# A change to a kernel

A Trainium2 kernel in raw Bass. Each change is traced through the code before it is run; then its result is given, and at the end why.

## The inputs

From the reference program:

~~~python
D_MODEL = 1024
BATCH = 1
SEQ = 512
DEPTH = 2
N_MIXERS = 2
N_HEADS = 16
HEAD_DIM = D_MODEL // N_HEADS
Q_BLOCK = 128
SGU_CHUNK = 128
SGU_WIDTH = 2 * D_MODEL
SGU_GROUPS = 16
SGU_GROUP_DIM = SGU_WIDTH // SGU_GROUPS
FFN_HIDDEN = ((8 * D_MODEL // 3 + 255) // 256) * 256
N_ATTN_LAYERS = (DEPTH + 1) // 2
N_SGU_LAYERS = DEPTH // 2
NORM_EPS = 1e-6
LN_EPS = 1e-5
kernel_name = "fox_gmlp_interleaved_hybrid"
_drawn_inputs = setup_inputs
def setup_inputs(seed: int = 0) -> dict:
    key = jax.random.key(seed)
    ks = jax.random.split(key, 20)
    f32 = jnp.float32
    D = D_MODEL
    def nrm(k, shape, fan_in):
        return jax.random.normal(k, shape, f32) * (fan_in ** -0.5)
    def gain(k, shape):
        return 1.0 + 0.05 * jax.random.normal(k, shape, f32)
    x = jax.random.normal(ks[0], (BATCH, SEQ, D), f32)
    mixer_norm_w = gain(ks[1], (DEPTH, D))
    attn_w_in = nrm(ks[2], (N_ATTN_LAYERS, D, 3 * D + N_HEADS), D)
    attn_b_f = jax.random.uniform(ks[3], (N_ATTN_LAYERS, N_HEADS), f32, 1.0, 6.0)
    attn_w_out = nrm(ks[4], (N_ATTN_LAYERS, D, D), D)
    sgu_w_in = nrm(ks[5], (N_SGU_LAYERS, D, 2 * SGU_WIDTH), D)
    sgu_ln_g = gain(ks[6], (N_SGU_LAYERS, SGU_WIDTH))
    sgu_ln_b = 0.02 * jax.random.normal(ks[7], (N_SGU_LAYERS, SGU_WIDTH), f32)
    sgu_w_s = nrm(ks[8], (N_SGU_LAYERS, SGU_GROUPS, SGU_CHUNK, SGU_CHUNK), SGU_CHUNK)
    sgu_b_s = 1.0 + 0.1 * jax.random.normal(ks[9], (N_SGU_LAYERS, SGU_GROUPS, SGU_CHUNK), f32)
    sgu_w_out = nrm(ks[10], (N_SGU_LAYERS, SGU_WIDTH, D), SGU_WIDTH)
    ffn_norm_w = gain(ks[11], (DEPTH, D))
    ffn_w_in = nrm(ks[12], (DEPTH, D, 2 * FFN_HIDDEN), D)
    ffn_w_out = nrm(ks[13], (DEPTH, FFN_HIDDEN, D), FFN_HIDDEN)
    final_norm_w = gain(ks[14], (D,))
    return {"x": x, "mixer_norm_w": mixer_norm_w, "attn_w_in": attn_w_in,
            "attn_b_f": attn_b_f, "attn_w_out": attn_w_out, "sgu_w_in": sgu_w_in,
            "sgu_ln_g": sgu_ln_g, "sgu_ln_b": sgu_ln_b, "sgu_w_s": sgu_w_s,
            "sgu_b_s": sgu_b_s, "sgu_w_out": sgu_w_out, "ffn_norm_w": ffn_norm_w,
            "ffn_w_in": ffn_w_in, "ffn_w_out": ffn_w_out, "final_norm_w": final_norm_w}
def setup_inputs(seed=0):
    import zlib
    import numpy as np
    out = dict(_drawn_inputs(seed))
    spreads = {}
    factors = {'sgu_ln_g': 3.29, 'sgu_ln_b': 8.0}
    for name, (base, spread) in spreads.items():
        noise = np.random.default_rng([zlib.crc32(name.encode()), seed]).standard_normal(out[name].shape)
        drawn = base * np.exp(spread * noise) if base else spread * noise
        out[name] = __import__('jax').numpy.asarray(drawn.astype(out[name].dtype))
    for name, factor in factors.items():
        out[name] = (out[name] * factor).astype(out[name].dtype)
    return out
~~~

## The kernel

This version passes the check below. Parts that the changes do not touch are left out, as marked.

~~~python
from contextlib import ExitStack
import concourse.bass as bass
from concourse import mybir
F32 = mybir.dt.float32
F32R = mybir.dt.float32r
ALU = mybir.AluOpType
ACT = mybir.ActivationFunctionType
P = 128
T = 512
D = 1024
KD = D // P
TT = T // P
H = 16
HD = D // H
PAIRS = H // 2
STEPS = 2 * TT
G = 16
GW = 2 * D
# ... lines 19 to 22 left out
KC = 8
NORM_EPS = 1e-6
# ... lines 25 to 28 left out
CHUNK0, TILE0 = {}, {}
_c = _t = 0
for _name, _chunks, _tiles in PHASES:
    CHUNK0[_name], TILE0[_name] = _c, _t
# ... lines 33 to 39 stand in the diff
        self.sem, self.n, self.turn = sem, 0, 0
    def inc(self, ins):
        ins.then_inc(self.sem, 1)
        self.n += 1
        return self.now()
    def now(self):
        return self.turn + self.n
class Loop:
    def __init__(self, eng, first, end, own=()):
        self.eng, self.first, self.end, self.own = eng, first, end, own
# ... lines 50 to 62 left out
def ge(eng, sem, value):
    if not isinstance(value, int) or value > 0:
        eng.wait_ge(sem, value)
# ... lines 66 to 70 left out
def trunk_kernel(nc, x, mixer_norm_w, attn_w_in, attn_b_f, attn_w_out, sgu_w_in, sgu_ln_g, sgu_ln_b,
                 sgu_w_s, sgu_b_s, sgu_w_out, ffn_norm_w, ffn_w_in, ffn_w_out, final_norm_w, out):
    ctx = ExitStack()
    with ctx:
        top = [32 + nc.sbuf_base]
        def at(name, shape, dt, offset):
            return nc.alloc_sbuf_tensor_at(name, shape, dt, offset=offset)
        def place(name, shape, dt=F32):
            size = 4
            for s in shape[1:]:
                size *= s
            t = at(name, shape, dt, top[0])
            top[0] += -(-size // 32) * 32
            return t
        def sem(name):
            return ctx.enter_context(nc.semaphore(name))
        top[0] = -(-top[0] // 32) * 32
        xT = place("xT", [P, KD, T])
        xh_at = top[0]
        xh = place("xh", [P, KD, T], F32R)
        xl_at = top[0]
        xl = place("xl", [P, KD, T], F32R)
# ... lines 93 to 95 left out
        tmp = place("tmp", [P, 4, T])
        rms = place("rms", [P, T])
        sq = place("sq", [P, 2, T])
        sqsum = place("sqsum", [P, T])
        ident = place("ident", [P, P])
        ones = place("ones", [P, P])
        nw = place("nw", [P, 32])
        nw_rows = place("nw_rows", [32, P])
        rcol = place("rcol", [P, TT])
        cols = place("cols", [P, 4, TT])
# ... lines 106 to 117 stand in the diff
        S = place("S", [P, 2, T])
# ... lines 119 to 134 stand in the diff
        rinv = place("rinv", [P, 2, TT])
# ... lines 136 to 145 left out
        wsT = place("wsT", [P, G, P])
        ws = place("ws", [P, G, P])
# ... lines 148 to 156 left out
        bank = [ctx.enter_context(nc.psum_tensor(f"bank{b}", [P, T], F32)) for b in range(8)]
        dense = bank[0:4]
        ps_s = bank[4:6]
# ... lines 160 to 165 stand in the diff
        c_stored = sem("c_stored")
# ... lines 167 to 172 left out
        w_used = sem("w_used")
        wf_hi = sem("wf_hi")
# ... lines 175 to 180 stand in the diff
        x_done = sem("x_done")
        xh_done = sem("xh_done")
        xl_done = sem("xl_done")
# ... lines 184 to 198 stand in the diff
        e_done = sem("e_done")
# ... lines 200 to 205 left out
        ol_done = sem("ol_done")
# ... lines 207 to 211 left out
        ws_turned = sem("ws_turned")
        ws_ready = sem("ws_ready")
# ... lines 214 to 229 left out
        dve_step = sem("dve_step")
        pool_step = sem("pool_step")
        passed = {e.engine: sem(f"passed{n}") for n, e in enumerate((nc.scalar, nc.vector, nc.gpsimd))}
        w_view = {
            "v": attn_w_in[0].rearrange("(k p) n -> p k n", p=P),
            "qk": attn_w_in[0].rearrange("(k p) n -> p k n", p=P),
            "ao": attn_w_out[0].rearrange("(k p) n -> p k n", p=P),
            "in0": ffn_w_in[0].rearrange("(k p) n -> p k n", p=P),
            "out0": ffn_w_out[0].rearrange("(k p) n -> p k n", p=P),
# ... lines 239 to 248 left out
        def _(sp):
# ... lines 250 to 257 left out
            def whole(phase, slot, n, col, k0=0, ks=KC):
                h = ks // 2
                load(slot, n, [(raw[:, slot, 0:h, :], w_view[phase][:, k0:k0 + h, bass.ds(col, CW)]),
                               (raw[:, slot, h:ks, :], w_view[phase][:, k0 + h:k0 + ks, bass.ds(col, CW)])])
# ... lines 262 to 269 stand in the diff
                                              (raw[:, slot, :, P:CW], w[:, :, bass.ds(p * P + D, P)])])
# ... lines 271 to 281 left out
            with Loop(sp, 0, PAIRS // 2 - 1) as i:
# ... lines 283 to 290 stand in the diff
                    for b in range(2):
                        whole(phase, b, i * 2 + (n0 + b), i * (2 * CW) + (col0 + b * CW))
                return body
# ... lines 294 to 298 left out
            def deep(phase, cuts):
# ... lines 300 to 307 left out
                return body
# ... lines 309 to 317 stand in the diff
                                 (sbc, sgu_b_s.rearrange("l g t -> l (g t)")[:, bass.ds(c * CW, CW)])):
                    sp.dma_start(dst[:, slot, :], src.partition_broadcast(P)).then_inc(ln_loaded[slot], 16)
# ... lines 320 to 334 left out
        def _(pool):
            step = Count(pool_step)
            nc.gpsimd.memset(ones[:, :], 1.0).then_inc(consts, 1)
# ... lines 338 to 354 stand in the diff
                pool.wait_ge(sq_done, r + 1)
                ge(pool, sq_added, r)
# ... lines 357 to 363 stand in the diff
                with Loop(pool, 0, KF // 2) as i:
# ... lines 365 to 373 stand in the diff
            pool.wait_ge(ws_loaded, 16)
            nc.gpsimd.affine_select(out=ws[:, :, :], in_=ws[:, :, :], compare_op=ALU.is_ge, fill=0.0, base=0,
                                    pattern=[[0, G], [-1, P]], channel_multiplier=1).then_inc(ws_masked, 1)
# ... lines 377 to 387 left out
            with Loop(pool, 0, 4, own=[(step, 4)]) as i:
                for b in range(2):
# ... lines 390 to 396 stand in the diff
                for _ in upper_parts(slot, n, ks, parts):
                    pass
            def upper_parts(slot, n, ks=KC, parts=1):
                act.wait_ge(w_loaded[slot], n * 16 + (32 - 16 * slot))
                ge(act, w_used, n - 1)
                for q in range(parts):
# ... lines 403 to 405 left out
                        ins.then_inc(w_hi, 1)
# ... lines 407 to 416 stand in the diff
                                         xT[:, bass.ds(k, 1), :].rearrange("p a t -> p (a t)"),
                                         ACT.Copy, scale=w).then_inc(xh_done, 1)
                ge(act, sq_added, r - 1)
# ... lines 420 to 451 stand in the diff
                act.wait_ge(s_shifted, S0 + 1)
                ge(act, et_done, S0 - 1)
                nc.scalar.activation(E[:, s % 2, 0:n], S[:, s % 2, 0:n], ACT.Exp, bias=smin[:, s % 2:s % 2 + 1],
                                     scale=-1.0, accum_out=rsum[:, b, s:s + 1]).then_inc(e_done, 1)
# ... lines 456 to 464 left out
                    .then_inc(oh_done, 1)
# ... lines 466 to 474 stand in the diff
                        copy_turned(p - 1, STEPS - 1)
# ... lines 476 to 483 left out
# ... lines 484 to 490 stand in the diff
                                k = i * 4 + (n // len(cuts) * 2 + e)
# ... lines 492 to 499 stand in the diff
                        nc.scalar.activation(tmp[:, e, :], tmp[:, e, :], ACT.Silu).then_inc(silu_done, 1)
                    upper(0, j * 2 + (CHUNK0[name] + 2))
                    for e in range(2):
                        act.wait_ge(tile_free, j * 4 + (TILE0[name] + e + 3))
                        nc.scalar.activation(ah[:, bass.ds(j * 2 + e, 1), :].rearrange("p a t -> p (a t)"),
                                             tmp[:, 2 + e, :], ACT.Copy).then_inc(ah_done, 1)
                    upper(1, j * 2 + (CHUNK0[name] + 3))
# ... lines 507 to 513 stand in the diff
                        act.wait_ge(tile_free, i * 4 + (TILE0["sv"] + 2 * b + t // 2 + 1))
# ... lines 515 to 519 left out
            with Loop(act, 0, 4) as i:
                for b in range(2):
# ... lines 522 to 524 left out
                    for e in range(2):
                        act.wait_ge(gated, i * 4 + (2 * b + e + 1))
                        nc.scalar.activation(gh[:, bass.ds(i * 4 + (2 * b + e), 1), :].rearrange("p a t -> p (a t)"),
                                             tmp[:, 2 + e, :], ACT.Copy).then_inc(gh_done, 1)
                    upper(b, i * 2 + (CHUNK0["su"] + b + 2))
# ... lines 530 to 535 stand in the diff
                        residual("out1", k, e, 4)
                if n + 2 < 12:
                    upper(n % 2, CHUNK0["out1"] + n + 2, 6 if n % 3 == 0 else KC)
                if n == 0:
# ... lines 540 to 546 stand in the diff
                nc.scalar.activation(y[:, t, :], y[:, t, :], ACT.Copy, scale=rcol[:, t:t + 1]).then_inc(y_scaled_act, 1)
        @block.vector
        def _(dve):
            step = Count(dve_step)
            def chained(ins):
                dve.wait_ge(dve_step, step.inc(ins))
            def tile_of(buf, k):
                return buf[:, bass.ds(k, 1), :].rearrange("p a t -> p (a t)")
            def lower_parts(slot, n, ks=KC, parts=1):
                dve.wait_ge(w_hi, n + 1)
                ge(dve, w_used, n - 1)
                for q in range(parts):
                    k0, k1 = ks * q // parts, ks * (q + 1) // parts
                    ins = nc.vector.tensor_tensor(wl[:, slot, k0:k1, :], raw[:, slot, k0:k1, :],
# ... lines 561 to 564 left out
            def lower(slot, n, ks=KC):
# ... lines 566 to 572 stand in the diff
                                               op1=ALU.subtract).then_inc(xl_done, 1)
            def newton(out_, mean, root, r, t):
                chained(nc.vector.reciprocal(r, root))
                chained(nc.vector.tensor_tensor(t, r, r, ALU.mult))
# ... lines 577 to 615 stand in the diff
                        wait_tile(dve, t // 2, first_done, m // 2, w_used, c)
                    ins = nc.vector.tensor_scalar(V[:, t, c * CW:(c + 1) * CW],
                                                  dense[(m + t // 2) % 4][:, t % 2 * CW:(t % 2 + 1) * CW],
# ... lines 619 to 643 stand in the diff
                                               in1=rms[:, :], op0=ALU.mult, op1=ALU.mult)\
                    .then_inc(tile_free, 1)
# ... lines 646 to 668 left out
            def out_lower(p):
                dve.wait_ge(oh_done, p + 1)
                nc.vector.tensor_tensor(tile_of(ol, p), ps_t[:, :], tile_of(oh, p).bitcast(F32), ALU.subtract)\
                    .then_inc(ol_done, 1)
# ... lines 673 to 686 stand in the diff
# ... lines 687 to 699 left out
            def residual(name, k, e, bank_, pair, chunk, norm):
                wait_tile(dve, e, first_done, pair + TILE0[name] // 2, w_used, chunk + CHUNK0[name])
                nc.vector.tensor_tensor(tile_of(xT, k), tile_of(xT, k), dense[bank_][:, :], ALU.add)\
                    .then_inc(tile_free, 1)
                if norm < 4:
                    input_lower(k + RES0[name], k, norm)
            def residual_pass(name, norm, cuts):
                per = 2 * len(cuts)
                with Loop(dve, 0, 2) as i:
                    for n in range(per):
                        if n % len(cuts) == len(cuts) - 1:
                            for e in range(2):
                                t = n // len(cuts) * 2 + e
                                residual(name, i * 4 + t, e, t, i * 2 + t // 2, i * per + n, norm)
# ... lines 714 to 720 stand in the diff
                        nc.vector.tensor_tensor(tmp[:, e, :], dense[e][:, :], rms[:, :], ALU.mult)\
                            .then_inc(tile_free, 1)
# ... lines 723 to 735 left out
# ... lines 736 to 743 stand in the diff
                            wait_tile(dve, t // 2, first_done, i * 2 + (TILE0["sv"] // 2 + b), w_used,
# ... lines 745 to 751 left out
                    for t in range(TT):
                        dve.wait_ge(vg_done, i * (2 * TT) + (b * TT + t + 1))
                        ins = nc.vector.bn_stats(stats[:, t, bass.ds(i * 2 + b, 1), :].rearrange("p a s -> p (a s)"),
# ... lines 755 to 764 stand in the diff
# ... lines 765 to 814 left out
            for n in range(12):
# ... lines 816 to 824 left out
                if n + 2 < 12:
# ... lines 826 to 832 stand in the diff
                    .then_inc(y_scaled_dve, 1)
        @block.tensor
        def _(pe):
            def product(out_, a, b, start, stop):
                nc.tensor.matmul(out_, a[0], b[1], start=start, stop=False)
                nc.tensor.matmul(out_, a[1], b[0], start=False, stop=False)
                return nc.tensor.matmul(out_, a[0], b[0], start=False, stop=stop)
            def w(slot, k, c0, c1):
                return wh[:, slot, k, c0:c1], wl[:, slot, k, c0:c1]
# ... lines 842 to 852 left out
            def by_tokens(m, b, slot, ready=None):
                for t in range(TT):
# ... lines 855 to 862 left out
                    if t == 1:
                        ins.then_inc(first_done, 1)
# ... lines 865 to 911 stand in the diff
# ... lines 912 to 920 left out
            def scores(p, s, b):
                a, i, n = s // TT, s % TT, (s % TT + 1) * P
                S0 = p * STEPS + s
                pe.wait_ge(tile_free, p * 2 + (TILE0["qk"] + 2))
                ge(pe, s_shifted, S0 - 1)
                r = slice(a * HD, (a + 1) * HD)
                nc.tensor.matmul(ps_s[s % 2][:, 0:n], qT[r, b, i * P:(i + 1) * P], kT[r, b, 0:n],
                                 start=True, stop=False, skip_group_check=True)
                nc.tensor.matmul(ps_s[s % 2][:, i * P:n], identr[:, :], mask[:, :],
                                 start=False, stop=True, skip_group_check=True).then_inc(s_done, 1)
# ... lines 931 to 954 left out
            def attend(p, b, first, last):
                for s in range(STEPS):
                    if s >= 3:
# ... lines 958 to 972 stand in the diff
# ... lines 973 to 975 left out
# ... lines 976 to 984 stand in the diff
                for b in range(2):
                    k0 = 0
                    for q, ks in enumerate(cuts):
                        chunk_ready(i * per + (CHUNK0[name] + n))
                        for e in range(2):
                            ins = by_features(i * 4 + (TILE0[name] + 2 * b + e), 2 * b + e, n % 2, e, ks, hi, lo, k0,
                                              q == 0, q == len(cuts) - 1, ready)
# ... lines 992 to 1012 stand in the diff
            def gate_v(c, b, ready=None):
# ... lines 1014 to 1030 stand in the diff
                    ins = by_features(c * 2 + (TILE0["su"] + e), 2 * b + e, b, e, KC, xh, xl)
# ... lines 1032 to 1048 left out
                pe.wait_ge(tile_free, TILE0["out1"] + k + 1)
# ... lines 1050 to 1054 left out
            for i in range(2):
                for b in range(2):
                    k0 = 0
                    for q, ks in enumerate((8, 8, 6)):
# ... lines 1059 to 1067 left out
                                turn_back(4 * i + 2 * b - 2 + e)
# ... lines 1069 to 1075 stand in the diff
    import numpy as np
# ... lines 1077 to 1089 left out
~~~

## The check

Each version is built for the chip and then run in the instruction-level simulator with its race detector on. The run must end, and the outputs must be finite and agree with the reference within bounds. A version can fail by a data race, a semaphore race, a deadlock, NaN or inf, wrong values, a read of memory that it has not written, or a refusal by the build. The simulator fills memory that was never written with NaN and refuses most reads of bytes that still belong to an earlier tile.

## Change 1, to the kernel above

~~~diff
--- before.py
+++ after.py
@@ -33,7 +33,7 @@
     _c += _chunks
     _t += _tiles
 CHUNKS = _c
-RES0 = {"x": 0, "ao": 8, "out0": 16, "so": 24, "out1": 32}
+RES0 = {"ao": 0, "out0": 8, "so": 16, "out1": 24}
 NORM_ROW = {0: 0, 1: 16, 2: 8, 3: 24}
 class Count:
     def __init__(self, sem):
@@ -106,12 +106,19 @@
         eps = place("eps", [P, 4])
         lncol = place("lncol", [P, TT, 2])
         rstd = place("rstd", [P, TT])
+        xsq = place("xsq", [P, TT])
         base = top[0]
         V = place("V", [P, TT, D])
         o_at = top[0]
         oh = place("oh", [P, KD, T], F32R)
         ol = place("ol", [P, KD, T], F32R)
         x_tok = at("x_tok", [P, TT, D], F32, o_at)
+        ol_at, kb = o_at + 4 * KD * T, 4 * KD * P
+        wf = at("wf", [P, KD, P], F32, ol_at)
+        wfh = at("wfh", [P, KD, P], F32R, ol_at + kb)
+        wfl = at("wfl", [P, KD, P], F32R, ol_at + 2 * kb)
+        fz = at("fz", [H, T], F32, ol_at + 3 * kb)
+        fa = at("fa", [H, T], F32, ol_at + 3 * kb + 4 * T)
         qT = place("qT", [P, 2, T])
         kT = place("kT", [P, 2, T])
         c_bc = place("c_bc", [P, 2, 2, T])
@@ -119,16 +126,10 @@
         E = place("E", [P, 2, T])
         ET = place("ET", [P, 2, T])
         o_tok = place("o_tok", [P, TT, P])
-        tri = place("tri", [P, T])
         mask = place("mask", [P, P], F32R)
         identr = place("identr", [P, P], F32R)
         mask32 = place("mask32", [P, P])
-        wf = place("wf", [P, KD, H])
-        wfh = place("wfh", [P, KD, H], F32R)
-        wfl = place("wfl", [P, KD, H], F32R)
-        bf = place("bf", [P, H])
-        fz = place("fz", [P, TT * H])
-        fa = place("fa", [P, TT * H])
+        bf = place("bf", [H, 1])
         cT = place("cT", [H, T])
         smin = place("smin", [P, 2])
         rsum = place("rsum", [P, 2, STEPS])
@@ -160,6 +161,7 @@
         ps_t, ps_o = bank[6], bank[7]
         x_loaded = [sem(f"x_loaded{t}") for t in range(TT)]
         nw_loaded = sem("nw_loaded")
+        wf_cleared = sem("wf_cleared")
         wf_loaded = sem("wf_loaded")
         ws_loaded = sem("ws_loaded")
         w_loaded = [sem("w_loaded0"), sem("w_loaded1")]
@@ -175,6 +177,7 @@
         wf_lo = sem("wf_lo")
         first_done = sem("first_done")
         tile_free = sem("tile_free")
+        xsq_done = sem("xsq_done")
         x_turned = sem("x_turned")
         nw_turned = sem("nw_turned")
         nw_ready = sem("nw_ready")
@@ -184,15 +187,16 @@
         sq_done = sem("sq_done")
         sq_added = sem("sq_added")
         summed = sem("summed")
+        mean_done = sem("mean_done")
         std_done = sem("std_done")
         r_done = sem("r_done")
+        spread = sem("spread")
+        rms_done = sem("rms_done")
         consts = sem("consts")
         identr_done = sem("identr_done")
         f_done = sem("f_done")
         fz_done = sem("fz_done")
         fe_done = sem("fe_done")
-        logf_done = sem("logf_done")
-        c_summed = sem("c_summed")
         c_ready = sem("c_ready")
         s_done = sem("s_done")
         s_shifted = sem("s_shifted")
@@ -262,8 +266,9 @@
             for c in range(4):
                 whole("v", c % 2, c, 2 * D + c * CW)
                 if c == 1:
-                    sp.dma_start(wf[:, :, :], w_view["v"][:, :, 3 * D:3 * D + H]).then_inc(wf_loaded, 16)
-                    sp.dma_start(bf[:, :], attn_b_f[0:1, :].partition_broadcast(P)).then_inc(wf_loaded, 16)
+                    sp.wait_ge(wf_cleared, 1)
+                    sp.dma_start(wf[:, :, 0:H], w_view["v"][:, :, 3 * D:3 * D + H]).then_inc(wf_loaded, 16)
+                    sp.dma_start(bf[:, :], attn_b_f.rearrange("l (h a) -> (l h) a", a=1)).then_inc(wf_loaded, 16)
             def load_qk(p, slot):
                 w = w_view["qk"]
                 load(slot, CHUNK0["qk"] + p, [(raw[:, slot, :, 0:P], w[:, :, bass.ds(p * P, P)]),
@@ -283,8 +288,8 @@
                 for b in range(2):
                     load_qk(i * 2 + (b + 2), b)
                     load_c(i * 2 + (b + 2), b)
-            def stream(phase, turns, body):
-                with Loop(sp, 0, turns) as i:
+            def stream(phase, turns, body, first=0):
+                with Loop(sp, first, turns) as i:
                     body(i, CHUNK0[phase])
             def columns(phase, col0=0):
                 def body(i, n0):
@@ -309,9 +314,10 @@
             stream("ao", 2, columns("ao"))
             stream("in0", KF // 2, ffn_in("in0"))
             stream("out0", 2, deep("out0", (8, 8, 6)))
+            columns("sv", GW)(0, CHUNK0["sv"])
             sp.wait_ge(w_used, CHUNK0["sv"])
             sp.dma_start(ws[:, :, :], sgu_w_s[0].rearrange("g t s -> t g s")).then_inc(ws_loaded, 16)
-            stream("sv", 4, columns("sv", GW))
+            stream("sv", 4, columns("sv", GW), 1)
             def load_ln(c, slot):
                 ge(sp, gated, 2 * (c - 1))
                 for dst, src in ((gbc, sgu_ln_g[0:1, bass.ds(c * CW, CW)]), (bbc, sgu_ln_b[0:1, bass.ds(c * CW, CW)]),
@@ -338,17 +344,15 @@
             for e, value in enumerate((NORM_EPS, LN_EPS, 1.0)):
                 nc.gpsimd.memset(eps[:, e:e + 1], value).then_inc(consts, 1)
             step.inc(nc.gpsimd.memset(ident[:, :], 0.0))
-            step.inc(nc.gpsimd.memset(tri[:, :], 1.0))
             step.inc(nc.gpsimd.memset(mask32[:, :], 0.0))
+            nc.gpsimd.memset(wf[:, :, :], 0.0).then_inc(wf_cleared, 1)
             pool.wait_ge(pool_step, step.now())
             nc.gpsimd.affine_select(out=ident[:, :], in_=ident[:, :], compare_op=ALU.not_equal, fill=1.0, base=0,
                                     pattern=[[-1, P]], channel_multiplier=1).then_inc(consts, 1)
-            nc.gpsimd.affine_select(out=tri[:, :], in_=tri[:, :], compare_op=ALU.is_ge, fill=0.0, base=0,
-                                    pattern=[[1, T]], channel_multiplier=-1).then_inc(consts, 1)
             nc.gpsimd.affine_select(out=mask32[:, :], in_=mask32[:, :], compare_op=ALU.is_ge, fill=MASKED, base=0,
                                     pattern=[[-1, P]], channel_multiplier=1).then_inc(consts, 1)
             def clear_sum(norm):
-                ge(pool, summed, norm)
+                ge(pool, summed, norm - 1)
                 step.inc(nc.gpsimd.memset(sqsum[:, :], 0.0))
                 pool.wait_ge(pool_step, step.now())
             def add_square(r, slot):
@@ -357,7 +361,9 @@
                 nc.gpsimd.tensor_tensor(sqsum[:, :], sqsum[:, :], sq[:, slot, :], ALU.add).then_inc(sq_added, 1)
             def sum_pass(name, norm):
                 clear_sum(norm)
-                with Loop(pool, 0, KD // 2) as i:
+                for b in range(2):
+                    add_square(RES0[name] + b, b)
+                with Loop(pool, 1, KD // 2) as i:
                     for b in range(2):
                         add_square(i * 2 + (RES0[name] + b), b)
             def ffn(layer):
@@ -365,9 +371,6 @@
                     for b in range(2):
                         pool.wait_ge(silu_done, i * 2 + (layer * KF + b + 1))
                         nc.gpsimd.tensor_tensor(tmp[:, b, :], tmp[:, b, :], rms[:, :], ALU.mult).then_inc(gr_done, 1)
-            clear_sum(0)
-            for k in range(KD):
-                add_square(k, k % 2)
             sum_pass("ao", 1)
             ffn(0)
             sum_pass("out0", 2)
@@ -390,7 +393,9 @@
                     gains(i * 2 + b, b)
             sum_pass("so", 3)
             ffn(1)
-            sum_pass("out1", 4)
+            clear_sum(4)
+            for k in range(KD - 1):
+                add_square(k + RES0["out1"], k % 2)
         @block.scalar
         def _(act):
             def upper(slot, n, ks=KC, parts=1):
@@ -407,10 +412,7 @@
                     yield
             def residual(name, k, slot, norm):
                 r = k + RES0[name]
-                if name == "x":
-                    act.wait_ge(x_done, k + 1)
-                else:
-                    act.wait_ge(tile_free, k + (TILE0[name] + 1))
+                act.wait_ge(tile_free, k + (TILE0[name] + 1))
                 if norm < 4:
                     w = nw[:, bass.ds(k + NORM_ROW[norm], 1)]
                     nc.scalar.activation(xh[:, bass.ds(k, 1), :].rearrange("p a t -> p (a t)"),
@@ -420,32 +422,43 @@
                 apart(act)
                 nc.scalar.activation(sq[:, slot, :], xT[:, bass.ds(k, 1), :].rearrange("p a t -> p (a t)"),
                                      ACT.Square).then_inc(sq_done, 1)
-            def norm_roots(norm, rows, columns):
-                act.wait_ge(summed, norm + 1)
-                if rows:
-                    nc.scalar.activation(tmp[:, 0, :], ps_s[0][:, :], ACT.Sqrt, bias=eps[:, 0:1], scale=1.0 / D)\
-                        .then_inc(std_done, 1)
-                if columns:
-                    nc.scalar.activation(cols[:, 0, :], ps_s[1][:, 0:TT], ACT.Sqrt, bias=eps[:, 0:1], scale=1.0 / D)\
-                        .then_inc(std_done, 1)
-            act.wait_ge(consts, 7)
+            def norm_root(norm):
+                act.wait_ge(mean_done, norm + 1)
+                nc.scalar.activation(cols[:, 0, :], cols[:, 1, :], ACT.Sqrt).then_inc(std_done, 1)
+            def norm_rows(n):
+                act.wait_ge(spread, n + 1)
+                nc.scalar.activation(rms[:, :], ps_s[0][:, :], ACT.Copy).then_inc(rms_done, 1)
+            act.wait_ge(consts, 6)
+            for t in range(TT):
+                act.wait_ge(x_loaded[t], 16)
+                if t > 0:
+                    act.wait_ge(xsq_done, t)
+                nc.scalar.activation(tmp[:, 0:2, :].rearrange("p a t -> p (a t)"), x_tok[:, t, :], ACT.Square,
+                                     accum_out=xsq[:, t:t + 1]).then_inc(xsq_done, 1)
+            norm_root(0)
             act.wait_ge(nw_ready, 1)
+            act.wait_ge(x_turned, KD)
             for k in range(KD):
-                residual("x", k, k % 2, 0)
+                nc.scalar.activation(xh[:, k, :], bank[k][:, :], ACT.Copy, scale=nw[:, k:k + 1]).then_inc(xh_done, 1)
                 if k == 3:
                     upper(0, 0)
             upper(1, 1)
+            for k in range(2, KD):
+                act.wait_ge(xl_done, k + 1)
+                nc.scalar.activation(xT[:, k, :], bank[k][:, :], ACT.Copy).then_inc(x_done, 1)
+            norm_rows(0)
             act.wait_ge(wf_loaded, 32)
             nc.scalar.activation(wfh[:, :, :], wf[:, :, :], ACT.Copy).then_inc(wf_hi, 1)
-            norm_roots(0, True, True)
             nc.scalar.activation(mask[:, :], mask32[:, :], ACT.Copy).then_inc(identr_done, 1)
             nc.scalar.activation(identr[:, :], ident[:, :], ACT.Copy).then_inc(identr_done, 1)
+            upper(0, 2)
+            upper(1, 3)
             act.wait_ge(fz_done, 1)
             nc.scalar.activation(fa[:, :], fa[:, :], ACT.Exp, scale=-1.0).then_inc(fe_done, 1)
             act.wait_ge(fe_done, 1)
-            nc.scalar.activation(fa[:, :], fa[:, :], ACT.Ln, bias=eps[:, 2:3]).then_inc(fe_done, 1)
-            for c in range(4):
-                upper(c % 2, c + 2)
+            nc.scalar.activation(fa[:, :], fa[:, :], ACT.Ln, bias=eps[0:H, 2:3]).then_inc(fe_done, 1)
+            upper(0, 4)
+            upper(1, 5)
             def exps(p, s, b):
                 i, n = s % TT, (s % TT + 1) * P
                 S0 = p * STEPS + s
@@ -466,9 +479,9 @@
             def attend(p, b, first, last):
                 split = upper_parts(b, p + (CHUNK0["qk"] + 2), KC, TT)
                 for s in range(STEPS):
-                    exps(p, s, b)
                     if s == 5 and not first:
                         out_upper(p - 1)
+                    exps(p, s, b)
                     if s >= 1:
                         copy_turned(p, s - 1)
                     elif not first:
@@ -484,7 +497,7 @@
             attend(PAIRS - 1, 1, False, True)
             def residual_pass(name, norm, cuts):
                 per = 2 * len(cuts)
-                with Loop(act, 0, 2) as i:
+                def half(i):
                     for n in range(per):
                         if n % len(cuts) == len(cuts) - 1:
                             for e in range(2):
@@ -492,8 +505,15 @@
                                 residual(name, k, e, norm)
                         size = cuts[(n + 2) % len(cuts)] if n + 2 < per else KC
                         upper(n % 2, i * per + (CHUNK0[name] + n + 2), size)
+                if RES0[name] == 0:
+                    half(0)
+                    half(1)
+                else:
+                    with Loop(act, 0, 2) as i:
+                        half(i)
             def ffn_in(name, layer, norm):
-                norm_roots(norm, True, False)
+                norm_root(norm)
+                norm_rows(norm)
                 with Loop(act, 0, KF // 2) as j:
                     for e in range(2):
                         act.wait_ge(tile_free, j * 4 + (TILE0[name] + e + 1))
@@ -507,7 +527,8 @@
             residual_pass("ao", 1, (8,))
             ffn_in("in0", 0, 1)
             residual_pass("out0", 2, (8, 8, 6))
-            norm_roots(2, True, True)
+            norm_root(2)
+            norm_rows(2)
             with Loop(act, 0, 4) as i:
                 for b in range(2):
                     for t in range(TT):
@@ -530,6 +551,8 @@
             residual_pass("so", 3, (8, 8))
             ffn_in("in1", 1, 3)
             for n in range(12):
+                if n == 11:
+                    nc.scalar.activation(cols[0:1, 2, 0:1], eps[0:1, 2:3], ACT.Sqrt)
                 if n % 3 == 2:
                     for e in range(2):
                         k = n // 3 * 2 + e
@@ -540,7 +563,7 @@
                     act.wait_ge(w_used, CHUNK0["out1"])
                     act.dma_start(fw[:, :], final_norm_w.rearrange("(a d) -> a d", a=1).partition_broadcast(P))\
                         .then_inc(fw_loaded, 16)
-            norm_roots(4, False, True)
+            norm_root(4)
             act.wait_ge(r_done, 5)
             act.wait_ge(y_copied, KD)
             for t in (1, 3):
@@ -566,7 +589,7 @@
                 for _ in lower_parts(slot, n, ks):
                     pass
             def input_lower(r, k, norm):
-                dve.wait_ge(xh_done, r + 1)
+                dve.wait_ge(xh_done, r + (KD + 1))
                 nc.vector.scalar_tensor_tensor(out=tile_of(xl, k), in0=tile_of(xT, k),
                                                scalar=nw[:, bass.ds(k + NORM_ROW[norm], 1)],
                                                in1=tile_of(xh, k).bitcast(F32), op0=ALU.mult,
@@ -577,39 +600,35 @@
                 chained(nc.vector.tensor_tensor(t, t, mean, ALU.mult))
                 chained(nc.vector.tensor_scalar(t, t, -0.5, 1.5, ALU.mult, ALU.add))
                 return nc.vector.tensor_tensor(out_, r, t, ALU.mult)
-            roots = [0]
-            def norm_scale(norm, rows, columns):
-                dve.wait_ge(summed, norm + 1)
-                if rows:
-                    roots[0] += 1
-                    dve.wait_ge(std_done, roots[0])
-                    chained(nc.vector.tensor_scalar(tmp[:, 1, :], ps_s[0][:, :], 1.0 / D, NORM_EPS, ALU.mult, ALU.add))
-                    ins = newton(rms[:, :], tmp[:, 1, :], tmp[:, 0, :], tmp[:, 2, :], tmp[:, 3, :])
-                if columns:
-                    if rows:
-                        chained(ins)
-                    roots[0] += 1
-                    dve.wait_ge(std_done, roots[0])
-                    chained(nc.vector.tensor_scalar(cols[:, 1, :], ps_s[1][:, 0:TT], 1.0 / D, NORM_EPS,
-                                                    ALU.mult, ALU.add))
-                    ins = newton(rcol[:, :], cols[:, 1, :], cols[:, 0, :], cols[:, 2, :], cols[:, 3, :])
-                ins.then_inc(r_done, 1)
+            def norm_scale(norm):
+                if norm > 0:
+                    dve.wait_ge(summed, norm)
+                else:
+                    dve.wait_ge(xsq_done, TT)
+                nc.vector.tensor_scalar(cols[:, 1, :], ps_s[1][:, 0:TT] if norm > 0 else xsq[:, :], 1.0 / D,
+                                        NORM_EPS, ALU.mult, ALU.add).then_inc(mean_done, 1)
+                dve.wait_ge(std_done, norm + 1)
+                newton(rcol[:, :], cols[:, 1, :], cols[:, 0, :], cols[:, 2, :], cols[:, 3, :]).then_inc(r_done, 1)
                 dve.wait_ge(r_done, norm + 1)
-            dve.wait_ge(consts, 7)
+            dve.wait_ge(consts, 6)
             dve.wait_ge(nw_turned, 1)
-            nc.vector.tensor_copy(nw[:, :], ps_o[:, 0:32]).then_inc(nw_ready, 1)
+            nc.vector.tensor_copy(nw[:, :], bank[0][:, 0:32]).then_inc(nw_ready, 1)
             dve.wait_ge(nw_ready, 1)
+            norm_scale(0)
+            dve.wait_ge(x_turned, KD)
             for k in range(KD):
-                dve.wait_ge(x_turned, k + 1)
-                nc.vector.tensor_copy(xT[:, k, :], bank[4 + k % 4][:, :]).then_inc(x_done, 1)
-                input_lower(k, k, 0)
-                if k == 4:
+                dve.wait_ge(xh_done, k + 1)
+                if k < 2:
+                    nc.vector.tensor_copy(xT[:, k, :], bank[k][:, :])
+                nc.vector.scalar_tensor_tensor(out=xl[:, k, :], in0=bank[k][:, :], scalar=nw[:, k:k + 1],
+                                               in1=xh[:, k, :].bitcast(F32), op0=ALU.mult,
+                                               op1=ALU.subtract).then_inc(xl_done, 1)
+                if k == 3:
                     lower(0, 0)
             lower(1, 1)
             dve.wait_ge(wf_hi, 1)
             nc.vector.tensor_tensor(wfl[:, :, :], wf[:, :, :], wfh[:, :, :].bitcast(F32), ALU.subtract)\
                 .then_inc(wf_lo, 1)
-            norm_scale(0, True, True)
             def values(c, m):
                 for t in range(TT):
                     if t % 2 == 0:
@@ -619,25 +638,23 @@
                                                   rcol[:, t:t + 1], None, ALU.mult)
                     if t % 2 == 1:
                         ins.then_inc(tile_free, 1)
+            ones_row = ones[0:H, 0:1].broadcast_to([H, T])
             for c in range(4):
                 values(c, TILE0["v"] + 2 * c)
-                if c == 0:
+                lower(c % 2, c + 2)
+                if c == 1:
                     dve.wait_ge(f_done, 1)
-                    for t in range(TT):
-                        step.inc(nc.vector.scalar_tensor_tensor(
-                            out=fz[:, t * H:(t + 1) * H], in0=ps_o[:, t * H:(t + 1) * H], scalar=rcol[:, t:t + 1],
-                            in1=bf[:, :], op0=ALU.mult, op1=ALU.add))
-                    dve.wait_ge(dve_step, step.now())
+                    dve.wait_ge(rms_done, 1)
+                    chained(nc.vector.tensor_tensor(fz[:, :], ps_o[0:H, :], rms[0:H, :], ALU.mult))
+                    chained(nc.vector.tensor_scalar(fz[:, :], fz[:, :], bf[:, 0:1], None, ALU.add))
                     nc.vector.scalar_tensor_tensor(out=fa[:, :], in0=fz[:, :], scalar=-1.0, in1=fz[:, :],
                                                    op0=ALU.mult, op1=ALU.max).then_inc(fz_done, 1)
-                if c == 1:
+                if c == 2:
                     dve.wait_ge(fe_done, 2)
-                    nc.vector.scalar_tensor_tensor(out=fz[:, :], in0=fz[:, :], scalar=0.0, in1=fa[:, :],
-                                                   op0=ALU.min, op1=ALU.subtract).then_inc(logf_done, 1)
-                if c == 3:
-                    dve.wait_ge(c_summed, 1)
-                    nc.vector.tensor_copy(cT[:, :], ps_t[0:H, :]).then_inc(c_ready, 1)
-                lower(c % 2, c + 2)
+                    chained(nc.vector.scalar_tensor_tensor(out=fz[:, :], in0=fz[:, :], scalar=0.0, in1=fa[:, :],
+                                                           op0=ALU.min, op1=ALU.subtract))
+                    nc.vector.tensor_tensor_scan(cT[:, :], ones_row, fz[:, :], 0.0, ALU.mult, ALU.add)\
+                        .then_inc(c_ready, 1)
             def queries(p, b):
                 dve.wait_ge(first_done, p + (TILE0["qk"] // 2 + 1))
                 nc.vector.scalar_tensor_tensor(out=qT[:, b, :], in0=dense[2 * b][:, :], scalar=-(HD ** -0.5),
@@ -673,14 +690,13 @@
             def attend(p, b, first, last):
                 split = lower_parts(b, p + (CHUNK0["qk"] + 2), KC, TT)
                 for s in range(STEPS):
+                    if s == 5 and not first:
+                        out_lower(p - 1)
                     shift(p, s, b)
                     if s == 2 and not first:
                         normalised(p - 1, 1, 1 - b)
-                    if s == 5:
-                        if not first:
-                            out_lower(p - 1)
-                        if not last:
-                            queries(p + 1, 1 - b)
+                    if s == 5 and not last:
+                        queries(p + 1, 1 - b)
                     if s == 6:
                         normalised(p, 0, b)
                     if s >= TT:
@@ -714,7 +730,8 @@
                         size = cuts[(n + 2) % len(cuts)] if n + 2 < per else KC
                         lower(n % 2, i * per + (CHUNK0[name] + n + 2), size)
             def ffn_in(name, layer, norm):
-                norm_scale(norm, True, False)
+                norm_scale(norm)
+                dve.wait_ge(rms_done, norm + 1)
                 with Loop(dve, 0, KF // 2) as j:
                     for e in range(2):
                         wait_tile(dve, e, first_done, j * 2 + TILE0[name] // 2, w_used, j * 2 + CHUNK0[name])
@@ -736,8 +753,8 @@
             residual_pass("ao", 1, (8,))
             ffn_in("in0", 0, 1)
             residual_pass("out0", 2, (8, 8, 6))
-            norm_scale(2, True, True)
-            with Loop(dve, 0, 4) as i:
+            norm_scale(2)
+            def gate_v(i, turned):
                 for b in range(2):
                     for t in range(TT):
                         if t % 2 == 0:
@@ -755,10 +772,15 @@
                                                  vt[:, bass.ds(i * 4 + 2 * b, 2), t, :])
                     ins.then_inc(stats_done, 1)
                     lower(b, i * 2 + (CHUNK0["sv"] + b + 2))
-            for q in range(4):
-                dve.wait_ge(ws_turned, q + 1)
-                nc.vector.tensor_copy(wsT[:, 4 * q:4 * q + 4, :],
-                                      bank[6 + q % 2].rearrange("p (g t) -> p g t", t=P)).then_inc(ws_ready, 1)
+                    if turned:
+                        for q in range(2 * b, 2 * b + 2):
+                            dve.wait_ge(ws_turned, q + 1)
+                            nc.vector.tensor_copy(wsT[:, 4 * q:4 * q + 4, :],
+                                                  bank[6 + q % 2].rearrange("p (g t) -> p g t", t=P))\
+                                .then_inc(ws_ready, 1)
+            with Loop(dve, 0, 3) as i:
+                gate_v(i, False)
+            gate_v(3, True)
             dve.wait_ge(stats_done, 8)
             for t in range(TT):
                 ins = nc.vector.bn_aggr(lncol[:, t, :], stats[:, t, :, :].rearrange("p c s -> p (c s)"))
@@ -826,7 +848,7 @@
                     lower(n % 2, CHUNK0["out1"] + n + 2, 6 if n % 3 == 0 else KC)
             result(KD - 2)
             result(KD - 1)
-            norm_scale(4, False, True)
+            norm_scale(4)
             dve.wait_ge(y_copied, KD)
             for t in (0, 2):
                 nc.vector.tensor_scalar(y[:, t, :], y[:, t, :], rcol[:, t:t + 1], None, ALU.mult)\
@@ -865,47 +887,47 @@
                 return ins
             def chunk_ready(n):
                 pe.wait_ge(w_lo, n + 1)
-            def norm_sums(norm, rows, columns):
-                pe.wait_ge(sq_added, KD * (norm + 1))
-                if rows:
-                    ins = nc.tensor.matmul(ps_s[0][:, :], ones[:, :], sqsum[:, :], start=True, stop=True)
-                if columns:
-                    for t in range(TT):
-                        ins = nc.tensor.matmul(ps_s[1][:, t:t + 1], sqsum[:, t * P:(t + 1) * P], ones[:, 0:1],
-                                               start=True, stop=True)
+            def norm_sums(norm):
+                last = norm == 4
+                pe.wait_ge(sq_added, KD * norm - (1 if last else 0))
+                if last:
+                    pe.wait_ge(sq_done, KD * norm)
+                for t in range(TT):
+                    ins = nc.tensor.matmul(ps_s[1][:, t:t + 1], sqsum[:, t * P:(t + 1) * P], ones[:, 0:1],
+                                           start=True, stop=not last)
+                    if last:
+                        ins = nc.tensor.matmul(ps_s[1][:, t:t + 1], sq[:, 1, t * P:(t + 1) * P], ones[:, 0:1],
+                                               start=False, stop=True)
                 ins.then_inc(summed, 1)
-            pe.wait_ge(consts, 7)
+            def norm_spread(norm):
+                pe.wait_ge(r_done, norm + 1)
+                for t in range(TT):
+                    ins = nc.tensor.matmul(ps_s[0][:, t * P:(t + 1) * P], rcol[:, t:t + 1].broadcast_to([P, P]),
+                                           ident[:, :], start=True, stop=True)
+                ins.then_inc(spread, 1)
+            pe.wait_ge(consts, 6)
             pe.wait_ge(nw_loaded, 32)
-            nc.tensor.transpose(ps_o[:, 0:32], nw_rows[:, :], ident[0:32, 0:32]).then_inc(nw_turned, 1)
-            for k in range(KD):
-                if k == 3:
-                    pe.wait_ge(nw_ready, 1)
-                ge(pe, x_done, k - 3)
-                for t in range(TT):
-                    if k == 0:
-                        pe.wait_ge(x_loaded[t], 16)
-                    ins = nc.tensor.transpose(bank[4 + k % 4][:, t * P:(t + 1) * P], x_tok[:, t, k * P:(k + 1) * P],
+            nc.tensor.transpose(bank[0][:, 0:32], nw_rows[:, :], ident[0:32, 0:32]).then_inc(nw_turned, 1)
+            pe.wait_ge(nw_ready, 1)
+            for t in range(TT):
+                pe.wait_ge(x_loaded[t], 16)
+                for k in range(KD):
+                    ins = nc.tensor.transpose(bank[k][:, t * P:(t + 1) * P], x_tok[:, t, k * P:(k + 1) * P],
                                               ident[:, :])
-                ins.then_inc(x_turned, 1)
+                    if t == TT - 1:
+                        ins.then_inc(x_turned, 1)
             for c in range(4):
                 chunk_ready(c)
                 by_tokens(TILE0["v"] + 2 * c, 2 * (c % 2), c % 2, (xl_done, 0) if c == 0 else None).then_inc(w_used, 1)
                 if c == 0:
-                    pe.wait_ge(x_done, KD)
-                    norm_sums(0, True, True)
+                    pe.wait_ge(x_done, KD - 2)
+                    norm_spread(0)
+                if c == 1:
                     pe.wait_ge(wf_lo, 1)
-                    for t in range(TT):
-                        for k in range(KD):
-                            ins = product(ps_o[:, t * H:(t + 1) * H],
-                                          (xh[:, k, t * P:(t + 1) * P], xl[:, k, t * P:(t + 1) * P]),
-                                          (wfh[:, k, :], wfl[:, k, :]), k == 0, k == KD - 1)
+                    for k in range(KD):
+                        ins = product(ps_o[:, :], (wfh[:, k, :], wfl[:, k, :]), (xh[:, k, :], xl[:, k, :]),
+                                      k == 0, k == KD - 1)
                     ins.then_inc(f_done, 1)
-                if c == 2:
-                    pe.wait_ge(logf_done, 1)
-                    for t in range(TT):
-                        ins = nc.tensor.matmul(ps_t[0:H, t * P:T], fz[:, t * H:(t + 1) * H], tri[:, 0:T - t * P],
-                                               start=(t == 0), stop=(t == TT - 1), skip_group_check=True)
-                    ins.then_inc(c_summed, 1)
             def qk_part(p, b, part):
                 e, q = part // TT, part % TT
                 m = p * 2 + (TILE0["qk"] + e)
@@ -958,15 +980,30 @@
                         weigh(p, s - 3)
                     elif not first:
                         weigh(p - 1, s + STEPS - 3)
-                    scores(p, s, b)
                     if s == 5 and not first:
                         turn_out(p - 1, p * STEPS + 4)
+                    scores(p, s, b)
                     if not last:
                         qk_part(p + 1, 1 - b, s)
+                    elif s < STEPS - 1:
+                        out_part(0, 2 * s, 2 * s + 2)
                     if s >= 1:
                         turn(p, s - 1, s == 5 and not first)
                     elif not first:
                         turn(p - 1, STEPS - 1)
+            def out_part(c, first, end):
+                n = CHUNK0["ao"] + c
+                for u in range(first, end):
+                    k, e = u // 2, u % 2
+                    if u == 0:
+                        chunk_ready(n)
+                    if k == 0:
+                        ge(pe, tile_free, TILE0["ao"] + 2 * c + e - 3)
+                    pe.wait_ge(ol_done, k + 1)
+                    ins = product(dense[2 * c + e][:, :], w(c, k, e * P, (e + 1) * P), (oh[:, k, :], ol[:, k, :]),
+                                  k == 0, k == KD - 1)
+                    if k == KD - 1:
+                        ins.then_inc((first_done, w_used)[e], 1)
             for part in range(STEPS):
                 qk_part(0, 0, part)
             attend(0, 0, True, False)
@@ -976,9 +1013,15 @@
             attend(PAIRS - 1, 1, False, True)
             weigh(PAIRS - 1, STEPS - 3)
             turn(PAIRS - 1, STEPS - 1)
+            out_part(1, 0, 4)
             weigh(PAIRS - 1, STEPS - 2)
+            out_part(1, 4, 6)
             weigh(PAIRS - 1, STEPS - 1)
+            out_part(1, 6, 10)
             turn_out(PAIRS - 1, PAIRS * STEPS)
+            out_part(1, 10, 14)
+            out_part(0, 14, 16)
+            out_part(1, 14, 16)
             def residual_pass(name, cuts, hi, lo, ready, i):
                 per = 2 * len(cuts)
                 n = 0
@@ -992,21 +1035,22 @@
                         ins.then_inc(w_used, 1)
                         k0 += ks
                         n += 1
-            def ffn_in_chunk(name, j, half, ready=None):
+            def ffn_in_chunk(name, j, half, ready=None, between=None):
                 chunk_ready(j * 2 + (CHUNK0[name] + half))
                 for e in range(2):
+                    if e == 1 and between:
+                        between()
                     ins = by_features(j * 4 + (TILE0[name] + 2 * half + e), 2 * half + e, half, e, KC, xh, xl,
                                       ready=ready if e == 0 else None)
                 ins.then_inc(w_used, 1)
             def ffn_in(name, norm):
-                ffn_in_chunk(name, 0, 0, (xl_done, KD * norm))
-                norm_sums(norm, True, False)
+                ffn_in_chunk(name, 0, 0, (xl_done, KD * norm), lambda: norm_sums(norm))
+                norm_spread(norm)
                 ffn_in_chunk(name, 0, 1)
                 with Loop(pe, 1, KF // 2) as j:
                     ffn_in_chunk(name, j, 0)
                     ffn_in_chunk(name, j, 1)
-            with Loop(pe, 0, 2) as i:
-                residual_pass("ao", (8,), oh, ol, (ol_done, 0), i)
+            residual_pass("ao", (8,), oh, ol, None, 1)
             ffn_in("in0", 1)
             with Loop(pe, 0, 2) as i:
                 residual_pass("out0", (8, 8, 6), ah, al, (al_done, 0), i)
@@ -1014,17 +1058,21 @@
                 chunk_ready(c + CHUNK0["sv"])
                 by_tokens(c * 2 + TILE0["sv"], 2 * b, b, ready).then_inc(w_used, 1)
             gate_v(0, 0, (xl_done, KD * 2))
-            norm_sums(2, True, True)
+            norm_sums(2)
             gate_v(1, 1)
-            with Loop(pe, 1, 4) as i:
+            norm_spread(2)
+            with Loop(pe, 1, 3) as i:
                 gate_v(i * 2, 0)
                 gate_v(i * 2 + 1, 1)
             pe.wait_ge(ws_masked, 1)
-            for q in range(4):
-                ge(pe, ws_ready, q - 1)
-                for g in range(4):
-                    ins = nc.tensor.transpose(bank[6 + q % 2][:, g * P:(g + 1) * P], ws[:, 4 * q + g, :], ident[:, :])
-                ins.then_inc(ws_turned, 1)
+            for c in (6, 7):
+                gate_v(c, c - 6)
+                for q in range(2 * (c - 6), 2 * (c - 6) + 2):
+                    ge(pe, ws_ready, q - 1)
+                    for g in range(4):
+                        ins = nc.tensor.transpose(bank[6 + q % 2][:, g * P:(g + 1) * P], ws[:, 4 * q + g, :],
+                                                  ident[:, :])
+                    ins.then_inc(ws_turned, 1)
             def gate_u(c, b):
                 chunk_ready(c + CHUNK0["su"])
                 for e in range(2):
@@ -1069,7 +1117,7 @@
                         k0 += ks
             turn_back(KD - 2)
             turn_back(KD - 1)
-            norm_sums(4, False, True)
+            norm_sums(4)
 _INPUTS = ["x", "mixer_norm_w", "attn_w_in", "attn_b_f", "attn_w_out", "sgu_w_in", "sgu_ln_g", "sgu_ln_b",
            "sgu_w_s", "sgu_b_s", "sgu_w_out", "ffn_norm_w", "ffn_w_in", "ffn_w_out", "final_norm_w"]
 def kernel(**inputs):
~~~

### Trace

1. Hunks in order.
- RES0 loses "x"; all offsets fall by 8.
- `xsq` is added. `wf`, `wfh`, `wfl`, `fz`, `fa` move inside `ol`; `tri` goes; `bf` becomes [H, 1].
- Semaphores: `wf_cleared`, `xsq_done`, `mean_done`, `spread`, `rms_done` in; `logf_done`, `c_summed` out.
- SP: `wf` load waits for `wf_cleared`; "sv" turn 0 is issued before the `ws` load.
- Pool: `wf` is zeroed; `sum_pass` is peeled; the last norm adds only 7 squares.
- ACT: squares of `x_tok`; `xh` and most of `xT` from eight banks; `norm_root`, `norm_rows`; order in `attend`; "ao" unrolled; a dummy Sqrt.
- DVE: `norm_scale` on columns only; gate sums by scan; `out_lower` before `shift`; `gate_v` with `turned`.
- PE: all 8 banks for x; `norm_sums`, `norm_spread`, f product in `ps_o`; `out_part` inside the last `attend`; `ws` transposes between the last `gate_v` calls.

2. Overlay. `x_tok` takes 4·1024·4 = 16384 bytes, exactly `oh`. In `ol`, `kb` = 4096: `wf` 0, `wfh` 4096, `wfl` 8192, `fz` 12288, `fa` 14336, end 16384. Is `ol` written while PE still reads `wfh`? DVE waits `f_done` at c == 1, and the first `out_lower` is at p = 1, later on the same queue. No overlap in time. The attention layout's placed space shrinks.

3. Constants. `consts` gets 1 + 3 + ident + mask32 = 6, matching all three waits of 6. `wf` is zeroed over 128 columns, SP waits `wf_cleared`, and the DMA fills 16; so every byte ACT copies into `wfh` is written. `bf` shares `wf_loaded`, awaited at the total 32, and reaches DVE through `wf_hi`.

4. Opening banks. `nw` turns into `bank[0]`; PE waits `nw_ready` before overwriting it. Transposes fill bank k = 0..7, and ACT and DVE both wait `x_turned` 8. For each k, ACT reads the bank (`xh_done`), then DVE reads after `xh_done` k+1, then ACT for k ≥ 2 after `xl_done` k+1. No two engines share a bank at once.
Can PE start c = 0 in bank 0 while it is still read? Readiness for c = 0 is `(xl_done, 0)`; the body that consumes it is left out, but a wait of k+1 matches the increments. Banks 0 and 1 have their `xT` copy on DVE ahead of the `xl_done` instruction, and VectorE's queue is strict FIFO. Banks 2 and 3 belong to c = 1, after `pe.wait_ge(x_done, KD - 2)`; there are exactly 6 such increments (k = 2..7). The same wait frees bank 4 for `norm_spread(0)` and bank 7 for the f product.

5. Opening deadlock. ACT: `upper(0, 0)`, `upper(1, 1)`, copies (need `xl_done` 8), `norm_rows(0)`. DVE at k == 3 needs `w_hi` 1, issued by ACT with no DVE wait after `mean_done`. PE c = 0 needs `w_lo` 1, then `r_done` 1, then gives `spread`. ACT goes on to `wfh`, `upper(0, 2)` (w_used 1), `upper(1, 3)` (w_used 2, from PE c = 1, which needs only `w_lo` 2). PE then waits `wf_lo`, given by DVE before `values(0)`. DVE after `lower(1, 3)` waits `f_done` and `rms_done`, then gives `fz_done`; ACT proceeds to `upper(0, 4)`. DVE's `lower(0, 4)` needs that and has already given `fz_done`. No cycle.

6. First norm and gates. ACT sums x² of each token into `xsq[:, t]`; waits `xsq_done` t separate the shared `tmp` writes. `mean_done`, `std_done`, `r_done` chain the Newton step. In `norm_spread`, out[m, n] = Σ rcol[k,t]·ident[k,n] = rcol[n,t], so `rms` is the row form.
f product: lhsT `wfh` [128,128], rhs `xh` [128,512]; rows 0..15 are gates. `fz` times `rms[0:H]`, plus `bf`, each `chained`. Scan: state = 1·state + fz, a running sum over tokens, which the triangular matmul computed. PSUM appears as one input only. `scores` overwrites bank 4 after ACT's `norm_rows(0)` read: it waits a qk `tile_free`, which DVE gives after `rms_done`.

7. Residual counts. `xh_done` and `xl_done` still start at 8, so `r + (KD + 1)` fits; `sq_done` now starts at 0. With register indices a wait `r - 1` would be negative at r = 0; "ao" is unrolled on ACT through `half(0)`, `half(1)`, and Pool peels b = 0, 1, so `ge` skips as integers. Loop trips begin at r = 2.
`norm_sums(1)` waits `sq_added` 8; `clear_sum(2)` waits `summed` 1, after PE read `sqsum`. Norm 4: 24 + 7 = 31 adds, `sq_done` 32. The eighth square has e = 1, slot 1, and PE adds `sq[:, 1]`; nobody rewrites that slot. Each two-matmul column group closes before the next `start=True`, so cleared bits do no harm by the Trainium skill's PSUM page.

8. `rms` is now written by ACT. Does DVE's gate phase read it unordered, since no `rms_done` ≥ 3 is printed there? ACT runs `norm_rows(2)` before its "sv" loop; DVE waits `vg_done` from that loop, and ScalarE is strict FIFO. Pool's read follows `silu_done`, also later on ACT. In the other direction, `spread` needs `r_done`, which DVE gives after its old reads and after `gr_done` consumers. Ordered.

9. Attend order. PE at s = 5: `turn_out(p-1, p*8+4)`, `scores`, `turn(p, 4, True)`. The first needs `copy_turned(p, 3)`, which ACT does at s = 4. ACT then runs `out_upper`, DVE `out_lower`, and neither awaits scores 5; shift and exps of 5 come after. `scores(p, 5)` needs shift 3. No circle.

10. `out_part(0)` in the last attend: weights in slot 0 for chunk ao0 were split during attend p = 6. Banks 0, 1: at TILE0["ao"] = 24 the waits are `tile_free` 21 and 22, covering tiles 20 and 21 of p = 6. At s = 6, k = 6 needs `ol_done` 7, from DVE's s = 5 step. Chunk ao1 is split in attend p = 7, before PE's tail; its banks 2, 3 hold tiles 22, 23 and wait 23, 24. k = 7 follows `turn_out(7)`. Increments come in order: first_done, w_used for c = 0, then c = 1. PE then takes i = 1 only, chunks ao2 and ao3; two plus two is four.

11. "sv". SP: the early loads need `w_lo` no higher than the `ws` wait implies, and the stream resumes at 1. PE covers c = 0, 1, then 2..5, then 6, 7. DVE: q = 0, 1 after b = 0, q = 2, 3 after b = 1; PE's q = 2 needs `ws_ready` 1. `gate_v(7)` needs a lower half issued in DVE trip i = 2. No cycle; `norm_spread(2)` needs `r_done` 3, given before DVE's gate work.

12. Dummy Sqrt writes `cols[0:1, 2, 0:1]`. DVE's norm 3 use precedes `r_done` 4, hence `spread` and ACT's `norm_rows(3)`; norm 4's reciprocal follows `std_done` 5. Ordered both ways.

13. Weighing. No fault was found. The riskiest new access is the c = 0 matmul into bank 0 while the other banks are still being copied; the DVE copy for `k < 2` ahead of `xl_done`, with `x_done` for the rest, closes it. Residual doubt lies in left-out bodies and the zero-step stationary operand, on whose legality the Trainium skill does not say. The forecast is a pass.

Verdict before the run: it passes the check (chance of passing: 85 in 100).

### Result

The version passed the check.

## Why change 1 passed

A near version failed with a data race:

~~~text
PsumBankConflict: PSUM bank conflict (core 0): Activation READ(bank0) and the earlier DVE READ(bank0) both use PSUM bank 0, partitions 0-31, and nothing orders them: the earlier instruction is DVE instruction #8 and engine Activation is only synchronized with DVE instructions through #1.
Prior Instruction I-1906 : DVE TensorCopy wait:S[x_turned]>=8 out=[dt.float32@xT_49_set:[[4096, 128], [1, 512]]] in=[dt.float32@bank0_set:[[512, 128], [1, 512]]] 
[cut]
~~~

From that version to this one (the hunks that bear on the fault; 6 others are left out):

~~~diff
--- before.py
+++ after.py
@@ -448,6 +443,9 @@
                 if k == 3:
                     upper(0, 0)
+            upper(1, 1)
+            for k in range(2, KD):
+                act.wait_ge(xl_done, k + 1)
+                nc.scalar.activation(xT[:, k, :], bank[k][:, :], ACT.Copy).then_inc(x_done, 1)
             norm_rows(0)
-            upper(1, 1)
             act.wait_ge(wf_loaded, 32)
             nc.scalar.activation(wfh[:, :, :], wf[:, :, :], ACT.Copy).then_inc(wf_hi, 1)
@@ -617,6 +618,7 @@
             dve.wait_ge(x_turned, KD)
             for k in range(KD):
-                nc.vector.tensor_copy(xT[:, k, :], bank[k][:, :])
                 dve.wait_ge(xh_done, k + 1)
+                if k < 2:
+                    nc.vector.tensor_copy(xT[:, k, :], bank[k][:, :])
                 nc.vector.scalar_tensor_tensor(out=xl[:, k, :], in0=bank[k][:, :], scalar=nw[:, k:k + 1],
                                                in1=xh[:, k, :].bitcast(F32), op0=ALU.mult,
@@ -919,4 +921,5 @@
                 by_tokens(TILE0["v"] + 2 * c, 2 * (c % 2), c % 2, (xl_done, 0) if c == 0 else None).then_inc(w_used, 1)
                 if c == 0:
+                    pe.wait_ge(x_done, KD - 2)
                     norm_spread(0)
                 if c == 1:
~~~

After `act.wait_ge(x_turned, KD)` and `dve.wait_ge(x_turned, KD)`, ACT and DVE both read the eight banks of transposed x, so each bank needs an order between the two engines' reads. `dve.wait_ge(xh_done, k + 1)` now precedes `nc.vector.tensor_copy(xT[:, k, :], bank[k][:, :])`, so DVE touches bank k only after ACT's `xh` read.

In the near version the copy stood before that wait. The message shows it: the DVE TensorCopy of bank0 waits only `x_turned`>=8, and Activation's READ(bank0) is synchronized with DVE only through #1. Two reads count: the skill's PSUM page says any two different engines on one bank and quadrant collide, reads against reads included.

For k from 2 to 7 the copy moved to ACT behind `act.wait_ge(xl_done, k + 1)`, after DVE's last read of that bank. Those six copies raise `x_done`, and `pe.wait_ge(x_done, KD - 2)` stands before `norm_spread(0)` writes bank 4 and before chunk 1 takes banks 2 and 3. Banks 0 and 1 are covered for chunk 0 by `xl_done`, since VectorE's queue is strict FIFO; the consumer of `(xl_done, 0)` is left out.

On a chip. No chip run of this version is shown, and a pass in the simulator leaves that open.

The trace in hindsight. The forecast was right. Step 4 decided it, with the order ACT, DVE on each bank and then ACT again for k from 2; the last step then named PE's write to bank 0 as riskiest, while the near run failed on the ACT and DVE reads.

Step 5 is false in "with no DVE wait after `mean_done`": ACT runs `act.wait_ge(nw_ready, 1)` after `norm_root(0)`. DVE gives `nw_ready` before `norm_scale(0)`, so its finding of no cycle stands.

Steps 4 (body behind `(xl_done, 0)`), 8 (`vg_done` and `gr_done`) and 11 (SP's `load`) rested on left-out lines. The pass settles, for build and simulator, the broadcast stationary operand and those orders.

To carry over. When a change lets two engines evacuate the same PSUM banks, give each bank an explicit order between their reads as well as their writes, and then an order before the next matmul into it.
